# A change to a kernel

A Trainium2 kernel in Tile for eight cores. Each change is traced through the code before it is run; then its result is given, and at the end why.

## The inputs

From the reference program:

~~~python
D_MODEL = 1024
BATCH = 1
SEQ = 1024
DEPTH = 1
A_WIDTH = D_MODEL // 2
A_HEAD = 64
A_HEADS = A_WIDTH // A_HEAD
A_DECAY_RANK = 64
A_ICLR_RANK = 64
A_GATE_RANK = 128
GN_EPS = 64e-5
B_WIDTH = D_MODEL // 2
B_BLOCKS = 8
B_BLOCK = B_WIDTH // B_BLOCKS
CONV_WIDTH = 4
LRU_C = 8.0
IN_COLS = 3 * A_WIDTH + 2 * B_WIDTH + 2 * D_MODEL
N_GROUPS = 4
EXPERTS_PER_GROUP = 8
N_EXPERTS = N_GROUPS * EXPERTS_PER_GROUP
TOP_K = 2
D_EXPERT = 256
EPS = 1e-6
kernel_name = 'hybrid_rwkv7_rglru_hmoe_adaln'
~~~

The reference program's inputs, by name, type and shape, before any split over the cores:

~~~text
x: bfloat16 [1, 1024, 1024]
c: bfloat16 [1, 1024]
w_ada: bfloat16 [1, 1024, 6144]
b_ada: bfloat16 [1, 6144]
g_mix: bfloat16 [1, 1024]
w_in: bfloat16 [1, 1024, 4608]
mu_rkv: bfloat16 [1, 1536]
mu_wag: bfloat16 [1, 3, 1024]
w0: bfloat16 [1, 512]
w1: bfloat16 [1, 1024, 64]
w2: bfloat16 [1, 64, 512]
a0: bfloat16 [1, 512]
a1: bfloat16 [1, 1024, 64]
a2: bfloat16 [1, 64, 512]
g1: bfloat16 [1, 1024, 128]
g2: bfloat16 [1, 128, 512]
k_k: bfloat16 [1, 512]
k_a: bfloat16 [1, 512]
r_k: bfloat16 [1, 8, 64]
lnx_g: bfloat16 [1, 512]
lnx_b: bfloat16 [1, 512]
conv_w: bfloat16 [1, 4, 1, 512]
conv_b: bfloat16 [1, 512]
w_rgate: bfloat16 [1, 8, 64, 64]
b_rgate: bfloat16 [1, 512]
w_igate: bfloat16 [1, 8, 64, 64]
b_igate: bfloat16 [1, 512]
lam: bfloat16 [1, 512]
p_a: bfloat16 [1, 512, 1024]
p_b: bfloat16 [1, 512, 1024]
w_out: bfloat16 [1, 1024, 1024]
g_ffn: bfloat16 [1, 1024]
w_rg: bfloat16 [1, 1024, 4]
b_rg: bfloat16 [1, 4]
w_re: bfloat16 [1, 1024, 32]
b_re: bfloat16 [1, 32]
w1e: bfloat16 [1, 32, 1024, 256]
w3e: bfloat16 [1, 32, 1024, 256]
w2e: bfloat16 [1, 32, 256, 1024]
g_final: bfloat16 [1024]
w_ada_f: bfloat16 [1024, 2048]
b_ada_f: bfloat16 [2048]
~~~

## The kernel

This version passes the check below. Parts that the changes do not touch are left out, as marked.

~~~python
import math
from concourse import mybir
import concourse.bass as bass
from concourse.libnrt import PhysicalAddress
from concourse.replica_groups import get_dma_mask_from_physical, logical_to_physical_core_id
from concourse.kernels.custom_comms.mesh import tile_mesh_alltoall_device, tile_mesh_allgather_device
A = mybir.AluOpType
F = mybir.ActivationFunctionType
BF = mybir.dt.bfloat16
F32 = mybir.dt.float32
I32 = mybir.dt.int32
U32 = mybir.dt.uint32
# ... lines 13 to 276 stand in the diff
        "w0": c1, "a0": c1, "k_k": c1, "k_a": c1, "r_k": (None, ALLC, None), "lnx_g": c1, "lnx_b": c1,
        "conv_w": (None, None, None, ALLC), "conv_b": c1, "b_rgate": c1, "b_igate": c1, "lam": c1,
        "w2": (None, None, ALLC), "a2": (None, None, ALLC), "g2": (None, None, ALLC),
        "w_rgate": (None, ALLC, None, None), "w_igate": (None, ALLC, None, None),
    }
def kernel(tc, ins, outs):
    nc = tc.nc
    V, S, PE, PL, SY = nc.vector, nc.scalar, nc.tensor, nc.gpsimd, nc.sync
    pid = nc.partition_id()
    ins = {k: v[:] for k, v in ins.items()}
    outs = [o[:] for o in outs]
    with tc.sbuf_pool(name="sb", bufs=1) as sb, tc.psum_pool(name="ps", bufs=8) as pp:
        def T(name, shape, dt=F32):
            return sb.tile(shape, dt, name=name, tag=name, offset=OFFS[name])
        ps_n = [0]
        def PS(dt=F32):
            ps_n[0] += 1
            return pp.tile([128, 512 if dt == F32 else 1024], dt, name="ps%d" % ps_n[0], tag="ps")
        H = [slice(0, 64), slice(64, 128)]
        mm = PE.matmul
        with tc.manual_schedule():
# ... lines 298 to 307 left out
            vc = vec_tile("vc", [("c", 8)], SY)
            wa1 = T("wa1", [128, 8, 256], BF)
            wada = ins["w_ada"][0].rearrange("(k p) c -> p k c", p=128)
            S.dma_start(out=wa1[:], in_=wada[:, :, bass.ds(pid * 256, 256)])
            x_sb = T("x_sb", [128, 8, 1024], BF)
# ... lines 313 to 315 left out
            v1a = vec_tile("v1a", [("g_mix", 8), ("b_ada", 48), ("mu_wag", 24)], SY)
            xload(1)
            m1s = T("m1s", [128, 2])
            wv = ins["w_in"][0].rearrange("(k p) c -> p k c", p=128)
            win = T("win", [128, 8, 5, 64], BF)
            wl = T("wl", [128, 8, 256], BF)
# ... lines 322 to 332 left out
            onesf = T("onesf", [128, 128])
            PL.memset(onesf[:], 1.0)
            idf = T("idf", [128, 128])
            PL.affine_select(idf[:], onesf[:], [[-1, 128]], A.is_equal, 0.0, base=0, channel_multiplier=1)
            mhalf = T("mhalf", [128, 8])
            V.memset(mhalf[:], -0.5)
            eps = T("eps", [128, 4])
# ... lines 340 to 343 left out
            dg = T("dg", [128, 1025])
            V.memset(dg[:, 0:1], 0.0)
            xT = T("xT", [128, 8, 1025], BF)
            V.memset(xT[:, :, 0:1], 0.0)
            cur = T("cur", [128, 4, 516])
            V.memset(cur[0:64, :, 0:4], 0.0)
            idb = T("idb", [128, 128], BF)
# ... lines 351 to 356 left out
            vct = T("vct", [128, 8])
# ... lines 358 to 360 left out
            th_c = T("th_c", [128, 8])
            S.activation(th_c[:], vct[:], F.Tanh, scale=0.5)
            ca = T("ca", [128, 8])
            V.scalar_tensor_tensor(ca[:], th_c[:], 1.0, vct[:], A.add, A.mult)
            V.tensor_scalar(ca[:], ca[:], 0.5, None, A.mult)
            chl = T("chl", [128, 8, 2], BF)
            V.tensor_copy(chl[:, :, 0], ca[:])
            V.tensor_tensor(chl[:, :, 1], ca[:], chl[:, :, 0], A.subtract)
            def xtrans(i):
                pt = PS(BF)
# ... lines 371 to 373 left out
            ss = T("ss", [128, 8])
            sqs = T("sqs", [128, 1024])
            sqd = T("sqd", [128, 1024])
# ... lines 377 to 389 left out
            m1t = T("m1t", [128, 4])
# ... lines 391 to 393 left out
            m1g = T("m1g", [128, 8, 2])
            tile_mesh_allgather_device(tc, m1g[:], m1s[:], "R P F -> S P R F", replica_groups=G8)
            late_loads()
            lg = T("lg", [128, 8, 512], BF)
            lctx = tc.collective(replica_groups=G8, shared_outs=[lg[:]], sems=1)
            lcc = lctx.__enter__()
            v2 = T("v2", [18, 64], BF)
# ... lines 401 to 409 left out
            wa2 = T("wa2", [128, 8, 768], BF)
            SY.dma_start(out=wa2[:, :, 0:512], in_=wada[:, :, bass.ds(pid * 512 + 2048, 512)])
            SY.dma_start(out=wa2[:, :, 512:768], in_=ins["w_ada_f"].rearrange("(k p) c -> p k c", p=128)[:, :, bass.ds(pid * 256, 256)])
            wrg = T("wrg", [128, 2, 64], BF)
# ... lines 414 to 416 left out
            w2s = T("w2s", [128, 64], BF)
            SY.dma_start(out=w2s[0:64, :], in_=ins["w2"][0])
            SY.dma_start(out=w2s[64:128, :], in_=ins["a2"][0])
            g2s = T("g2s", [128, 64], BF)
            SY.dma_start(out=g2s[:], in_=ins["g2"][0])
            v1b = vec_tile("v1b", [("g_ffn", 8), ("g_final", 8), ("b_ada_f", 16)], SY)
            wgc = [T("wgc%d" % b, [128, 8, 512], BF) for b in range(4)]
            for b in range(4):
                SY.dma_start(out=wgc[b][:], in_=wv[:, :, 2560 + b * 512:2560 + (b + 1) * 512])
            blk = T("blk", [128, 128])
            PL.memset(blk[:], 0.0)
            PL.memset(blk[0:64, 0:64], 1.0)
# ... lines 429 to 457 stand in the diff
            pv1 = PS(BF)
            PE.transpose(pv1[:, 0:80], v1a[:], idb[0:80, 0:80])
            v1t = T("v1t", [128, 80])
            V.tensor_copy(v1t[:], pv1[:, 0:80])
            for i in range(4):
                xtrans(i)
# ... lines 464 to 476 stand in the diff
            s1 = T("s1", [128, 8])
            V.scalar_tensor_tensor(s1[:], mod1[:, 8:16], 1.0, VC("g_mix"), A.add, A.mult)
            b1hl = T("b1hl", [128, 8, 2], BF)
            V.tensor_copy(b1hl[:, :, 0], b1)
            V.tensor_tensor(b1hl[:, :, 1], b1, b1hl[:, :, 0], A.subtract)
            whi = T("whi", [128, 8, 320], BF)
            wlo = T("wlo", [128, 8, 320], BF)
            def wscale(k, lo, hi):
                wk = win[:, k, lo:hi, :].rearrange("p q c -> p (q c)")
                S.activation(whi[:, k, lo * 64:hi * 64], wk, F.Copy, scale=s1[:, k:k + 1])
                V.scalar_tensor_tensor(wlo[:, k, lo * 64:hi * 64], wk, s1[:, k:k + 1], whi[:, k, lo * 64:hi * 64], A.mult, A.subtract)
# ... lines 488 to 492 left out
            gb = T("gb", [128, 512])
# ... lines 494 to 508 left out
            def ev_mul(q, pq):
                V.tensor_tensor(cur[:, q, 4:516], pq[:], R[:], A.mult)
            def ev_bias(q):
                S.activation(cur[:, q, 4:516], cur[:, q, 4:516], F.Identity, bias=bias[:, q:q + 1])
            def ev_halo(q):
                V.tensor_copy(cur[64:128, q, 0:4], cur[0:64, q, 512:516])
            def evict(q, pq):
                ev_mul(q, pq)
                ev_bias(q)
                ev_halo(q)
# ... lines 519 to 523 left out
            lwF = T("lwF", [128, 8, 256])
            PL.tensor_copy(lwF[:, :, 0:128], wl[:, :, 0:128])
            PL.tensor_copy(lwF[:, :, 128:256], wl[:, :, 128:256])
            rs0 = T("rs0", [128, 8])
            V.tensor_scalar(rs0[:], ss[:], 1.0 / 1024, 1e-6, A.mult, A.add)
            rstd = T("rstd", [128, 8])
# ... lines 530 to 543 left out
            xo = T("xo", [128, 8, 129], BF)
            V.tensor_copy(xo[:], xT[:, :, bass.ds(pid * 128, 129)])
            R = T("R", [128, 512])
            V.tensor_copy(R[:], pR[:])
            Ro = T("Ro", [128, 129])
            V.tensor_copy(Ro[:], pRo[:, 0:129])
            ho = T("ho", [128, 8, 129])
# ... lines 551 to 597 left out
            cv = T("cv", [128, 18])
            V.tensor_copy(cv[:], pv2[:, 0:18])
            CV = lambda n, j=0: cv[:, c2[n] + j:c2[n] + j + 1]
            cx = T("cx", [128, 16])
# ... lines 602 to 604 left out
            mix = T("mix", [128, 3, 512])
            rr_, kk_, vv_ = mix[:, 0, :], mix[:, 1, :], mix[:, 2, :]
            tmqs = {}
            def mix_a(q):
                tmqs[q] = T("tmq%d" % q, [128, 512])
                S.activation(tmqs[q][:], cur[:, q, 4:516], F.Copy, scale=cx[:, q:q + 1])
            def mix_b(q):
                V.scalar_tensor_tensor(mix[:, q, :], cur[:, q, 3:515], CV("mu", q), tmqs[q][:], A.mult, A.add)
            def mixq(q):
                mix_a(q)
                mix_b(q)
            la = T("la", [128, 2, 128])
            lp = T("lp", [128, 2, 2, 128], BF)
# ... lines 618 to 627 left out
            lcc.remote_dma_broadcast_einops(lg[:], lp[:].rearrange("p a b c -> p (a b c)"), remote_sem=lcc.sems[0], repeat="R P F -> S P R F")
            lcc.wait_inc(lcc.sems[0], 16, acquire=[lg[:]])
            lctx.__exit__(None, None, None)
            lgv = lg[:].rearrange("p r (a b c) -> p r a b c", a=2, b=2)
# ... lines 632 to 635 left out
            sqk = T("sqk", [128, 512])
# ... lines 637 to 644 left out
            tl = T("tl", [128, 4])
# ... lines 646 to 652 left out
            lnk = T("lnk", [128, 512])
# ... lines 654 to 656 left out
            V.tensor_tensor(cx[:, 9:10], tl[:, 2:3], tl[:, 3:4], A.add)
            V.tensor_scalar(cx[:, 9:10], cx[:, 9:10], 4.0, None, A.mult)
            hhl = T("hhl", [128, 2, 8, 128], BF)
            V.tensor_copy(hhl[:, 0], ho[:, :, 1:129])
            V.tensor_tensor(hhl[:, 1], ho[:, :, 1:129], hhl[:, 0], A.subtract)
            kkn = T("kkn", [128, 512])
            V.scalar_tensor_tensor(kkn[:], kk_, CV("k_k"), lnk[:], A.mult, A.mult)
            pq2u = project_units(2)
            adv(pq2u, 4)
            evict(3, pq3)
            xc = T("xc", [128, 512])
# ... lines 668 to 677 stand in the diff
                    pgt = PS()
                    for j in range(4):
                        n = 0
                        for k in range(8):
                            for l in range(2):
                                mm(pgt[:, j * 128:(j + 1) * 128], wgc[b][:, k, j * 128:(j + 1) * 128], hhl[:, l, k, :], start=n == 0, stop=n == 15)
                                n += 1
                                if n % 4 == 0:
                                    gdone[b] = (pgt, b * 16 + j * 4 + n // 4)
                                    yield
            gdone = {}
            gu = gate_units()
            def fill(n):
                for _ in range(n):
                    next(gu, None)
            def gate_tanh(b):
                S.activation(tg[:, b * 4:b * 4 + 4, :].rearrange("p a t -> p (a t)"), gdone[b][0][:], F.Tanh, scale=0.5)
            pz, pa, pgg = PS(), PS(), PS()
            for h in range(2):
# ... lines 697 to 707 stand in the diff
            fl = lambda t: t[:].rearrange("p c t -> p (c t)")
            S.activation(fl(lw), pz[:], F.Tanh, scale=0.5, bias=cx[:, 3:4])
            ta = T("ta", [128, 512])
            S.activation(ta[:], pa[:], F.Tanh, scale=0.5, bias=cx[:, 4:5])
# ... lines 712 to 717 stand in the diff
            S.activation(Pi[:], Sc[:], F.Exp, scale=CW)
            S.activation(Pm[:, :, 1:65], Sc[:], F.Exp, scale=-CW)
            gat = T("gat", [128, 512])
            S.copy(gat[:], pgg[:])
            c8 = lambda ap: ap.rearrange("p (c t) -> p c t", c=8)
            kf = T("kf", [128, 512])
# ... lines 724 to 731 stand in the diff
            V.tensor_tensor(ar[:, :, 0, :], c8(kkn[:]), Pm[:, :, 0:64], A.mult)
# ... lines 733 to 739 stand in the diff
            brt = T("brt", [1, 36], BF)
            SY.dma_start(out=brt[:, 0:4], in_=ins["b_rg"])
            SY.dma_start(out=brt[:, 4:36], in_=ins["b_re"])
            hall = nc.dram_tensor("hall", [1024, 1024], BF)
            ybuf = nc.dram_tensor("ybuf", [1024, 1024], BF)
            zer = T("zer", [128, 1024], BF)
            def prod(width, lhs, rhs):
                nb = (8 * width) // 512
                ts = [PS() for _ in range(nb)]
                per = 512 // width
                for c in range(8):
                    for h in range(2):
                        mm(ts[c // per][H[h], (c % per) * width:(c % per + 1) * width], lhs(c, h), rhs(c, h), start=True, stop=True)
                return ts
            bt_l = lambda c, h: bt_[H[h], c, :]
            kt_l = lambda c, h: kt_[H[h], c, :]
            ar_l = lambda c, h: ar[H[h], c, :, :].rearrange("p a t -> p (a t)")
            a_l = lambda c, h: ar[H[h], c, 0, :]
            idh = lambda c, h: idf[H[h], H[h]]
            nidh = lambda c, h: nid[H[h], H[h]]
# ... lines 760 to 816 stand in the diff
            PL.tensor_copy(brf[:], brt[:])
            PL.memset(zer[:], 0.0)
            SY.dma_start(out=ybuf[:].rearrange("(r p) d -> p r d", p=128), in_=zer[:].unsqueeze(1).to_broadcast([128, 8, 1024]))
            onesb = T("onesb", [128, 128], BF)
            PL.memset(onesb[:], 1.0)
            ustr = T("ustr", [128, 128], BF)
            PL.affine_select(ustr[:], onesb[:], [[1, 128]], A.is_gt, 0.0, base=0, channel_multiplier=-1)
            PL.tensor_tensor(ustr[:], ustr[:], onesb[:], A.subtract)
            thr = T("thr", [128, 7])
            PL.iota(thr[:], [[128, 7]], base=128, channel_multiplier=0, allow_small_or_imprecise_dtypes=True)
            io11 = T("io11", [128, 11])
            PL.iota(io11[:], [[128, 11]], base=1, channel_multiplier=0, allow_small_or_imprecise_dtypes=True)
            io128 = T("io128", [128, 128])
            PL.iota(io128[:], [[1, 128]], base=0, channel_multiplier=0, allow_small_or_imprecise_dtypes=True)
            io20 = T("io20", [128, 20])
            PL.iota(io20[:], [[1, 20]], base=0, channel_multiplier=0, allow_small_or_imprecise_dtypes=True)
            vid = T("vid", [128, 8, 2])
            PL.iota(vid[:, :, 0], [[0, 8]], base=0, channel_multiplier=1, allow_small_or_imprecise_dtypes=True)
            PL.iota(vid[:, :, 1], [[128, 8]], base=-4096, channel_multiplier=0, allow_small_or_imprecise_dtypes=True)
            j128 = T("j128", [128, 4, 8])
            PL.iota(j128[:], [[128, 4], [0, 8]], base=1, channel_multiplier=0, allow_small_or_imprecise_dtypes=True)
            jofs = T("jofs", [128, 4])
            PL.iota(jofs[:], [[128, 4]], base=-384, channel_multiplier=0, allow_small_or_imprecise_dtypes=True)
            m018 = T("m018", [128, 4, 8])
            PL.memset(m018[:], 1.0)
            PL.memset(m018[:, :, 0:1], 0.0)
            NX = 5
            xgs = [T("xg%d" % i, [128, 1024], BF) for i in range(NX)]
            for t in xgs:
# ... lines 846 to 851 stand in the diff
            S.activation(ti[:], pg[1][:], F.Tanh, scale=0.5, bias=cx[:, 8:9])
            sv = T("sv", [128, 512])
            V.tensor_scalar(sv[:], tr[:], cx[:, 9:10], cx[:, 9:10], A.mult, A.add)
            V.scalar_tensor_tensor(ti[:], ti[:], 1.0, xc2[:], A.add, A.mult)
            tsv = tr
            S.activation(tsv[:], sv[:], F.Tanh)
            av = T("av", [128, 512])
            S.activation(av[:], sv[:], F.Exp, scale=-1.0)
# ... lines 860 to 922 stand in the diff
                    px = PS()
                    for j in range(4):
                        sel = idb[0:48, j0 + b * 4 + j:j0 + b * 4 + j + 1].to_broadcast([48, 128])
                        mm(px[:, j * 128:(j + 1) * 128], sel, mt[:, 0, :], start=True, stop=dt == BF)
                        if dt == F32:
                            mm(px[:, j * 128:(j + 1) * 128], sel, mt[:, 1, :], start=False, stop=True)
                    S.copy(t[:, b * 512:(b + 1) * 512], px[:])
                return t
            M = T("M", [128, 8, 128])
            fill(2)
            pM = prod(128, sq(T6t), sq(X))
            for b in range(2):
                (S.copy if b else V.tensor_copy)(M[:, b * 4:b * 4 + 4, :], pM[b][:].rearrange("p (c t) -> p c t", c=4))
# ... lines 936 to 941 stand in the diff
                p = PS()
                for c in range(8):
                    for h in range(2):
                        o = p[H[h], c * 64:(c + 1) * 64]
                        mm(o, l1(c, h), r1(c, h), start=True, stop=False)
                        mm(o, l2(c, h), r2(c, h), start=False, stop=True)
                return p
            Psi = T("Psi", [128, 8, 128])
            PL.memset(Psi[:], 0.0)
            V.tensor_tensor(Psi[:, :, 64:128], p8(prod2(sq(Bt), m2_l, sq(Kt), sq(Vt))), Pm[:, :, 64:65].to_broadcast([128, 8, 64]), A.mult)
            rkk = T("rkk", [128, 512])
            V.scalar_tensor_tensor(rkk[:], rr_, CV("r_k"), k2[:], A.mult, A.mult)
            W = tt("W")
            V.tensor_tensor(W[:], p8(prod(64, m1_l, sq(Arb))[0]), ar[:, :, 1, :], A.add)
            Y0 = T("Y0", [128, 512])
            S.copy(Y0[:], prod2(m2_l, sq(Arb), sq(Vt), sq(Ark))[:])
            ysd = T("ysd", [128, 8, 2, 128], BF)
            def ysplit(src, dp, h, lo_eng):
                d = ysd[H[dp], h * 4:h * 4 + 4, :, :]
                s4 = src[H[h], :].rearrange("p (r t) -> p r t", r=4)
                S.copy(d[:, :, 0, :], s4)
                if h == dp:
                    V.tensor_tensor(d[:, :, 1, :], s4, d[:, :, 0, :], A.subtract)
                else:
                    f = T("sh%d%d" % (dp, h), [128, 512])
                    S.copy(f[H[dp], :], src[H[h], :])
                    V.tensor_tensor(d[:, :, 1, :], f[H[dp], :].rearrange("p (r t) -> p r t", r=4), d[:, :, 0, :], A.subtract)
            gl = T("gl", [128, 512])
            S.activation(gl[:], gb[:], F.Gelu_apprx_tanh, bias=bias[:, 4:5])
            gate_tanh(0)
            S.preload_act_table_set("natural_log_exp_and_others")
            St = T("St", [128, 9, 128])
            V.memset(St[:, 0, :], 0.0)
            V.tensor_copy(St[:, 0, 0:64], id2[:])
            pG = PS()
            pY = PS()
            bon = T("bon", [128, 512])
            gg = T("gg", [128, 512])
            gbn = T("gbn", [128, 512])
            Gs = T("Gs", [128, 512])
            H8 = T("H8", [128, 64])
            for c in range(8):
                pc = PS()
# ... lines 985 to 1008 left out
            Y = T("Y", [128, 512])
# ... lines 1010 to 1012 left out
            yb = T("yb", [128, 512])
            V.tensor_tensor(yb[:], hb[:], gl[:], A.mult)
            fill(4)
            ysq = T("ysq", [128, 512])
# ... lines 1017 to 1021 left out
            v1u = T("v1u", [128, 32])
            V.tensor_copy(v1u[:], pvb[:, 0:32])
            mod2 = T("mod2", [128, 48])
# ... lines 1025 to 1031 left out
            mt = T("mt", [48, 2, 128], BF)
# ... lines 1033 to 1037 left out
            mm(pvr[:], blk[:], ysq[:], start=True, stop=True)
            lv = T("lv", [128, 512])
            S.activation(lv[:], pvr[:], F.Ln, scale=1.0 / 64, bias=eps[:, 2:3])
            S.activation(lv[:], lv[:], F.Exp, scale=-0.5)
            S.preload_act_table_set("exp_and_others")
            V.tensor_tensor(yc[:], yc[:], lv[:], A.mult)
            ya = T("ya", [128, 512])
            V.tensor_tensor(ya[:], yc[:], gbn[:], A.add)
            ysplit(ya, 0, 1, None)
            ysplit(ya, 0, 0, None)
            yrv = T("yrv", [128, 8, 256], BF)
            tile_mesh_alltoall_device(tc, yrv[:], ysd[:].rearrange("p r a t -> p r (a t)"), replica_groups=G8)
            fill(64)
            for b in range(1, 4):
                gate_tanh(b)
            g1row = bcast("g1row", 0, F32)
            wrs = T("wrs", [128, 8, 36])
            PL.tensor_tensor(wrs[:], wrf[:], mod2[:, 16:24].unsqueeze(2).to_broadcast([128, 8, 36]), A.mult)
            prb = PS()
            for k in range(8):
                mm(prb[:, 0:36], mod2[:, 8 + k:9 + k].to_broadcast([128, 128]), wrf[:, k, :], start=k == 0, stop=False)
            mm(prb[:, 0:36], onesf[0:1, :], brf[:], start=False, stop=True)
            rbias = T("rbias", [128, 36])
            V.tensor_copy(rbias[:], prb[:, 0:36])
            S.preload_act_table_set("natural_log_exp_and_others")
            mgg = T("mg", [128, 2, 8, 128])
            mg, mgb = mgg[:, 0], mgg[:, 1]
            mhl = T("mhl", [128, 2, 8, 128], BF)
# ... lines 1066 to 1083 left out
            x1t = T("x1t", [128, 1024])
# ... lines 1085 to 1093 left out
            sq2 = T("sq2", [128, 1024])
            fs = T("fs", [128, 8])
# ... lines 1096 to 1117 left out
            lm = T("lm", [128, 32])
# ... lines 1119 to 1123 left out
            b2row = bcast("b2row", 8, BF)
            s2row = bcast("s2row", 16, BF)
# ... lines 1126 to 1178 left out
            tile_f = T("tile_f", [128, 8])
# ... lines 1180 to 1301 left out
            with tc.collective(replica_groups=G8, shared_outs=[ev[:]], sems=2) as cc:
                for n in range(2):
                    for arm in tc.SwitchCoreId([mybir.EngineType.Pool], n=128):
                        r, ph = route(arm)
                        if r:
                            to = PhysicalAddress.from_phys(ph(0), node_id=arm.node_id_4)
                            for m in ((0, 1) if n == 0 else ()):
                                cc.remote_dma(ev[:, m, r - 1, :], fo[m][:], remote_sem=cc.sems[m], pid=to.pnc, routing_id=to.rid,
                                              dma_engine_mask=get_dma_mask_from_physical(ph(r), ph(0)))
                        else:
                            total = sum(bin(get_dma_mask_from_physical(ph(q), ph(0))).count("1") for q in range(1, 8))
                            if n == 0:
                                cc.wait_entry_barrier(synchronizes=[ev[:]])
                            cc.wait_inc(cc.sems[n], total, acquire=[ev[:, n]])
# ... lines 1316 to 1318 left out
~~~

## The check

Each version is built for the chip and then run in the instruction-level simulator with its race detector on. The run must end, and the outputs must be finite and agree with the reference within bounds. A version can fail by a data race, a semaphore race, a deadlock, NaN or inf, wrong values, a read of memory that it has not written, or a refusal by the build. The simulator fills memory that was never written with NaN and refuses most reads of bytes that still belong to an earlier tile. Tile gives a tile its slot at its first write; tiles of one tag take their slots in the order in which the code first writes them, while other ready work may be reordered; a deadlock over slots is found when the kernel is built.

## Change 1, to the kernel above

~~~diff
--- before.py
+++ after.py
@@ -13,264 +13,259 @@
 ALLC = ("core_a", "core_b", "hbm")
 G8 = [list(range(8))]
 CW = 0.5 * math.exp(-0.5)
-OFFS = {'Aak': 20512,
- 'Arb': 166944,
- 'Ark': 168992,
- 'Bt': 177184,
- 'FT': 171040,
- 'Gs': 140288,
- 'H8': 88576,
- 'Kt': 179232,
+OFFS = {'Aak': 129024,
+ 'Arb': 177824,
+ 'Ark': 188064,
+ 'Bt': 192160,
+ 'FT': 174624,
+ 'Gs': 170528,
+ 'H8': 188064,
+ 'Kt': 186016,
  'Lh': 32768,
- 'M': 129024,
- 'N': 148480,
- 'No32': 162848,
- 'No64': 164896,
- 'Nt': 160800,
- 'Pa': 195616,
- 'Pb': 160800,
- 'Pi': 61536,
- 'Pm': 150528,
- 'Psi': 146432,
- 'Q0': 193568,
- 'Q1': 197664,
- 'Q2': 171040,
- 'Qt0': 195616,
- 'Qt1': 199712,
- 'Qt2': 146432,
- 'R': 146432,
- 'Ro': 30816,
- 'Sc': 28736,
- 'St': 81920,
- 'T1': 171040,
- 'T1t': 173088,
- 'T2': 201760,
- 'T3': 160800,
- 'T4': 173088,
- 'T5': 148480,
- 'T5t': 197664,
- 'T6t': 162848,
- 'Tt2': 148480,
- 'Tt3': 129024,
- 'Tt4': 193568,
- 'Vt': 175136,
- 'W': 86528,
- 'X': 142336,
- 'Y': 152608,
- 'Y0': 158752,
- 'ar': 138240,
- 'av': 131072,
- 'b16': 81504,
- 'b1hl': 127136,
- 'b2row': 36864,
- 'b32': 142336,
- 'bb': 28736,
- 'bias': 211104,
- 'blk': 208032,
- 'bon': 129024,
- 'bq': 146432,
- 'brf': 210336,
- 'brt': 25216,
- 'bt0': 62304,
- 'bt1': 62816,
- 'bt_': 53344,
- 'btmp': 28992,
- 'bu0': 62560,
- 'bu1': 63072,
+ 'M': 139264,
+ 'Ntf': 131072,
+ 'P16': 2048,
+ 'P32': 145408,
+ 'P4': 2048,
+ 'P64': 196256,
+ 'P8': 10240,
+ 'Pi': 36928,
+ 'Pm': 168448,
+ 'Psi': 129024,
+ 'R': 147456,
+ 'Ro': 14400,
+ 'Sc': 8192,
+ 'St': 163840,
+ 'T1': 6144,
+ 'T16': 157696,
+ 'T1t': 8192,
+ 'T32': 181920,
+ 'T4': 36928,
+ 'T8': 6144,
+ 'Tt16': 139264,
+ 'Tt32': 165888,
+ 'Tt4': 0,
+ 'Tt64': 183968,
+ 'Tt8': 8192,
+ 'Vt': 170528,
+ 'W': 161792,
+ 'X': 161792,
+ 'Y': 186016,
+ 'Y0': 183968,
+ 'ar': 133120,
+ 'av': 165888,
+ 'b1hl': 95584,
+ 'b2row': 38912,
+ 'bb': 6144,
+ 'bias': 203424,
+ 'blk': 198304,
+ 'bon': 177824,
+ 'bq': 131072,
+ 'brf': 203040,
+ 'brt': 41600,
+ 'bt_': 12288,
+ 'btmp': 12576,
  'c4': 44032,
- 'ca': 37216,
- 'cen': 133632,
- 'chl': 181280,
- 'csum': 38912,
- 'cur': 45088,
- 'cv': 210752,
- 'cwa': 43008,
- 'cws': 50240,
- 'cwt': 44288,
- 'cwv': 44160,
- 'cx': 31808,
- 'dg': 114688,
- 'dl': 20544,
+ 'ca': 20736,
+ 'cen': 199328,
+ 'chl': 154880,
+ 'csum': 36864,
+ 'cur': 28672,
+ 'cv': 202336,
+ 'cwa': 40960,
+ 'cws': 66688,
+ 'cwt': 44160,
+ 'cwv': 44032,
+ 'cx': 203360,
+ 'dg': 80992,
+ 'dl': 80992,
  'eg': 36864,
- 'eid': 38912,
- 'eidi': 50304,
- 'eps': 211072,
- 'ev': 16384,
- 'fo0': 38912,
- 'fo1': 39936,
- 'fs': 102400,
+ 'eid': 34912,
+ 'eidi': 66560,
+ 'eps': 203008,
+ 'ev': 0,
+ 'fo0': 35840,
+ 'fo1': 34816,
+ 'fs': 87328,
  'fsq': 30720,
- 'g1row': 126976,
+ 'g1row': 116736,
  'g2row': 32768,
- 'g2s': 143744,
- 'gat': 154656,
- 'gb': 152608,
- 'gbn': 138240,
+ 'g2s': 140416,
+ 'gat': 190112,
+ 'gb': 194208,
+ 'gbn': 135168,
  'gbs': 33184,
- 'gc': 36960,
- 'ge': 36864,
+ 'gc': 36000,
+ 'ge': 34816,
  'gf': 33152,
- 'gg': 131072,
- 'gl': 156704,
- 'gq': 32896,
- 'h2b': 40960,
+ 'gg': 133120,
+ 'gl': 159744,
+ 'gq': 32768,
+ 'h2b': 41984,
  'h2t': 32768,
- 'hb': 203808,
- 'heT0': 49152,
- 'heT1': 49664,
- 'hhl': 134144,
- 'hin': 211200,
- 'ho': 16416,
- 'id2': 209376,
- 'idb': 208864,
- 'idf': 207520,
- 'idx': 50176,
- 'io11': 210944,
- 'io128': 133120,
- 'io20': 210848,
- 'j128': 210496,
- 'jofs': 211168,
- 'k2': 156704,
- 'kf': 18464,
- 'kkn': 22592,
- 'kt_': 18464,
- 'la': 26688,
- 'lane': 35968,
- 'lg': 53344,
- 'lm': 44032,
- 'lnb': 160800,
- 'lnk': 20544,
- 'lp': 30784,
+ 'hb': 181920,
+ 'heT0': 66048,
+ 'heT1': 65536,
+ 'hhl': 149504,
+ 'hin': 167936,
+ 'ho': 8192,
+ 'id2': 201440,
+ 'idb': 201952,
+ 'idf': 200160,
+ 'idx': 66624,
+ 'io11': 203456,
+ 'io128': 198816,
+ 'io20': 203264,
+ 'j128': 202208,
+ 'jofs': 203552,
+ 'k2': 159744,
+ 'kf': 2048,
+ 'kkn': 0,
+ 'kt_': 14336,
+ 'la': 4096,
+ 'lane': 36032,
+ 'lg': 68704,
+ 'lm': 44288,
+ 'lnb': 196256,
+ 'lnk': 38976,
+ 'lp': 12320,
  'lt': 40960,
- 'lv': 86016,
- 'lw': 18464,
- 'lwF': 61536,
- 'm01': 140288,
- 'm018': 210624,
- 'm1g': 63328,
- 'm1s': 61792,
- 'm1t': 36896,
- 'm2g': 210144,
- 'm2s': 65536,
- 'm2t': 4096,
- 'm4': 44288,
- 'mNb': 142592,
- 'mT32': 143104,
- 'mT64': 143360,
- 'mTR': 80480,
- 'mTb': 142848,
- 'mg': 81920,
- 'mhalf': 81888,
- 'mhl': 90112,
- 'minc': 81248,
- 'mix': 122880,
- 'mk': 138240,
- 'mlow': 61792,
- 'mod1': 127008,
- 'mod2': 140288,
- 'mt': 133632,
- 'mup': 62048,
- 'nid': 79968,
+ 'lv': 83968,
+ 'lw': 2048,
+ 'lwF': 129024,
+ 'm01': 137216,
+ 'm018': 202880,
+ 'm1g': 43584,
+ 'm1s': 42048,
+ 'm1t': 20480,
+ 'm2g': 202432,
+ 'm2s': 49152,
+ 'm2t': 0,
+ 'm4': 44160,
+ 'mL16': 43328,
+ 'mL2': 139904,
+ 'mL32': 42304,
+ 'mL4': 43072,
+ 'mL8': 42048,
+ 'mP16': 153600,
+ 'mP32': 154368,
+ 'mP4': 139648,
+ 'mP64': 167936,
+ 'mP8': 139264,
+ 'mT2': 140160,
+ 'mg': 100352,
+ 'mhalf': 95712,
+ 'mhl': 108544,
+ 'minc': 154624,
+ 'mix': 81920,
+ 'mk': 93312,
+ 'mlow': 42816,
+ 'mod1': 95488,
+ 'mod2': 158208,
+ 'mt': 157696,
+ 'mup': 145408,
+ 'negs': 42304,
+ 'nid': 153856,
  'oh': 32768,
- 'onesb': 209632,
- 'onesf': 207008,
+ 'onesb': 202624,
+ 'onesf': 200672,
  'pab': 32768,
- 'rbias': 131072,
- 'rcv': 0,
- 'rkk': 160800,
- 'rs0': 127168,
- 'rstd': 127200,
+ 'rbias': 87168,
+ 'rcv': 14336,
+ 'rkk': 157696,
+ 'rs0': 95616,
+ 'rstd': 95648,
  'rt': 44416,
  'rv': 34816,
- 's1': 127104,
- 's2row': 38912,
- 'sc_': 32768,
- 'sdat': 35712,
- 'sfrow': 36864,
- 'sge': 32896,
- 'sh01': 131072,
- 'sh10': 83968,
- 'shrow': 34816,
- 'slot': 33024,
- 'sq2': 98304,
- 'sqd': 134144,
- 'sqk': 22592,
- 'sqs': 122912,
- 'ss': 127072,
- 'ssum': 35712,
- 'sv': 2048,
+ 's1': 95680,
+ 's2row': 36864,
+ 'sc_': 33024,
+ 'sdat': 35520,
+ 'sfrow': 40960,
+ 'sge': 32768,
+ 'sh01': 129024,
+ 'sh10': 86016,
+ 'shrow': 36864,
+ 'slot': 32896,
+ 'sq2': 81920,
+ 'sqd': 85120,
+ 'sqk': 2048,
+ 'sqs': 76896,
+ 'ss': 95552,
+ 'ssum': 35520,
+ 'sv': 129024,
  't8': 44480,
- 'ta': 24640,
- 'tg': 114688,
- 'th0': 47104,
+ 'ta': 10240,
+ 'tg': 88064,
+ 'th0': 45056,
  'th1': 48128,
- 'th_c': 37184,
- 'thr': 211136,
- 'ti': 129024,
- 'tile_f': 36000,
- 'tl': 27712,
- 'tmq0': 24640,
- 'tmq1': 20544,
- 'tmq2': 22560,
- 'toh': 35520,
- 'tr': 0,
- 'ustr': 209888,
- 'v1a': 61536,
- 'v1b': 209120,
- 'v1t': 208544,
- 'v1u': 88064,
- 'v2': 81760,
- 'v2d': 28736,
+ 'th_c': 20768,
+ 'thr': 203520,
+ 'ti': 145408,
+ 'tile_f': 35968,
+ 'tl': 7168,
+ 'tmq0': 5120,
+ 'tmq1': 0,
+ 'tmq2': 12288,
+ 'toh': 35712,
+ 'tr': 157696,
+ 'ustr': 201184,
+ 'v1a': 42560,
+ 'v1b': 201696,
+ 'v1t': 199840,
+ 'v1u': 129024,
+ 'v2': 95360,
+ 'v2d': 12320,
  'vals': 35904,
- 'vc': 36896,
- 'vct': 37152,
- 'vid': 211008,
+ 'vc': 20480,
+ 'vct': 20800,
+ 'vid': 203200,
  'w13': 0,
- 'w2a': 65536,
- 'w2s': 143616,
- 'wa1': 32800,
- 'wa2': 32800,
- 'wgc0': 81920,
- 'wgc1': 90112,
- 'wgc2': 98304,
- 'wgc3': 106496,
- 'whi': 74848,
- 'win': 69728,
- 'wl': 118816,
- 'wlo': 129024,
- 'wout': 49152,
- 'wrf': 205856,
- 'wrg': 80992,
- 'wrs': 138240,
- 'wrt': 24640,
+ 'w2a': 49152,
+ 'w2s': 139520,
+ 'wa1': 16384,
+ 'wa2': 16384,
+ 'wgc0': 112640,
+ 'wgc1': 96256,
+ 'wgc2': 104448,
+ 'wgc3': 120832,
+ 'whi': 63584,
+ 'win': 36928,
+ 'wl': 89216,
+ 'wlo': 42048,
+ 'wout': 65536,
+ 'wrf': 176672,
+ 'wrg': 168192,
+ 'wrs': 86016,
+ 'wrt': 41024,
  'x1T': 32768,
- 'x1t': 94208,
- 'xT': 0,
- 'x_sb': 16416,
- 'xc': 24640,
- 'xc2': 26688,
- 'xch': 16416,
- 'xg0': 181280,
- 'xg1': 183328,
- 'xg2': 185376,
- 'xg3': 187424,
- 'xg4': 189472,
- 'xgT0': 38912,
- 'xgT1': 40960,
- 'xm0': 24640,
- 'xm1': 114688,
- 'xm2': 118784,
- 'xo': 28736,
- 'xown': 191520,
- 'ya': 88064,
- 'yb': 162848,
+ 'x1t': 96256,
+ 'xT': 47168,
+ 'x_sb': 0,
+ 'xc': 4096,
+ 'xc2': 174624,
+ 'xch': 141312,
+ 'xg0': 172576,
+ 'xg1': 147456,
+ 'xg2': 179872,
+ 'xg3': 137216,
+ 'xg4': 155648,
+ 'xgT0': 46080,
+ 'xgT1': 38912,
+ 'xm0': 0,
+ 'xm1': 4096,
+ 'xm2': 76896,
+ 'xo': 12320,
+ 'xown': 153600,
+ 'ya': 131072,
+ 'yb': 139264,
  'yc': 81920,
- 'yrv': 122880,
- 'ysd': 142336,
- 'ysq': 164896,
- 'yt0': 43008,
- 'yt1': 45056,
- 'zer': 158752}
+ 'yrv': 112640,
+ 'ysd': 143360,
+ 'ysq': 141312,
+ 'yt0': 34816,
+ 'yt1': 43008,
+ 'zer': 143360}
 def input_shard_spec():
     c1 = (None, ALLC)
     return {
@@ -429,29 +424,27 @@
             PL.memset(blk[64:128, 64:128], 1.0)
             nid = T("nid", [128, 128])
             id2 = T("id2", [128, 64])
+            negs = T("negs", [128, 64])
+            PL.memset(negs[:], -1.0)
             mlow = T("mlow", [128, 64])
             mup = T("mup", [128, 64])
             minc = T("minc", [128, 64])
             for h in range(2):
-                PL.affine_select(mlow[H[h], :], onesf[H[h], 0:64], [[-1, 64]], A.is_gt, 0.0, base=0, channel_multiplier=1)
-                PL.affine_select(mup[H[h], :], onesf[H[h], 0:64], [[1, 64]], A.is_gt, 0.0, base=0, channel_multiplier=-1)
+                PL.affine_select(mlow[H[h], :], negs[H[h], :], [[-1, 64]], A.is_gt, 0.0, base=0, channel_multiplier=1)
+                PL.affine_select(mup[H[h], :], negs[H[h], :], [[1, 64]], A.is_gt, 0.0, base=0, channel_multiplier=-1)
                 PL.affine_select(minc[H[h], :], onesf[H[h], 0:64], [[1, 64]], A.is_ge, 0.0, base=0, channel_multiplier=-1)
-            b16 = T("b16", [128, 4, 16])
-            b32 = T("b32", [128, 2, 32])
+            mL = {64: mlow}
+            for k in (2, 4, 8, 16, 32):
+                mL[k] = T("mL%d" % k, [128, 64])
+                for h in range(2):
+                    PL.affine_select(mL[k][H[h], :].rearrange("p (a b) -> p a b", b=k), mlow[H[h], :].rearrange("p (a b) -> p a b", b=k), [[k, 64 // k], [0, k]], A.is_ge, 0.0, base=k - 1, channel_multiplier=-1)
+            mT2 = T("mT2", [128, 64])
             for h in range(2):
-                t1 = T("bt%d" % h, [128, 4, 16])
-                PL.affine_select(t1[H[h], :, :], onesf[H[h], 0:64].rearrange("p (a b) -> p a b", a=4), [[-16, 4], [0, 16]], A.is_ge, 0.0, base=0, channel_multiplier=1)
-                PL.affine_select(b16[H[h], :, :], t1[H[h], :, :], [[16, 4], [0, 16]], A.is_ge, 0.0, base=15, channel_multiplier=-1)
-                t2 = T("bu%d" % h, [128, 2, 32])
-                PL.affine_select(t2[H[h], :, :], onesf[H[h], 0:64].rearrange("p (a b) -> p a b", a=2), [[-32, 2], [0, 32]], A.is_ge, 0.0, base=0, channel_multiplier=1)
-                PL.affine_select(b32[H[h], :, :], t2[H[h], :, :], [[32, 2], [0, 32]], A.is_ge, 0.0, base=31, channel_multiplier=-1)
-            b16f = b16[:].rearrange("p a b -> p (a b)")
-            b32f = b32[:].rearrange("p a b -> p (a b)")
-            mNb = T("mNb", [128, 64])
-            mTb = T("mTb", [128, 64])
-            mT32 = T("mT32", [128, 64])
-            mT64 = T("mT64", [128, 64])
-            mTR = T("mTR", [128, 2, 64])
+                PL.affine_select(mT2[H[h], :].rearrange("p (a b) -> p a b", b=2), mup[H[h], :].rearrange("p (a b) -> p a b", b=2), [[-2, 32], [0, 2]], A.is_ge, 0.0, base=0, channel_multiplier=1)
+            mP = {}
+            for k in (64, 32, 16, 8, 4):
+                mP[k] = T("mP%d" % k, [128, 64])
+                PL.tensor_tensor(mP[k][:], mL[k][:], mL[k // 2][:], A.subtract)
             m01 = T("m01", [128, 8, 64])
             PL.memset(m01[:], 1.0)
             PL.memset(m01[:, :, 0:1], 0.0)
@@ -464,13 +457,6 @@
             V.tensor_scalar(nid[:], idf[:], -1.0, None, A.mult)
             V.tensor_copy(id2[0:64, :], idf[0:64, 0:64])
             V.tensor_copy(id2[64:128, :], idf[64:128, 64:128])
-            V.scalar_tensor_tensor(mNb[:], mlow[:], -1.0, b16f, A.mult, A.mult)
-            V.scalar_tensor_tensor(mTb[:], mup[:], -1.0, b16f, A.mult, A.mult)
-            V.scalar_tensor_tensor(mT32[:], mup[:], -1.0, b32f, A.mult, A.mult)
-            V.scalar_tensor_tensor(mT64[:], mup[:], -1.0, mT32[:], A.mult, A.subtract)
-            V.tensor_tensor(mT32[:], mT32[:], mTb[:], A.subtract)
-            V.tensor_scalar(mTR[:, 0, :], mup[:], -1.0, None, A.mult)
-            V.tensor_copy(mTR[:, 1, :], minc[:])
             mod1 = T("mod1", [128, 16])
             V.tensor_tensor(mod1[:], m1g[:].rearrange("p r f -> p (r f)"), VCA("b_ada", 0, 16), A.add)
             b1 = mod1[:, 0:8]
@@ -668,10 +654,7 @@
             xc2 = T("xc2", [128, 512])
             V.tensor_scalar(xc[:], cur[:, 3, 4:516], CV("conv", 3), CV("conv_b"), A.mult, A.add)
             V.scalar_tensor_tensor(xc2[:], cur[:, 3, 3:515], CV("conv", 2), xc[:], A.mult, A.add)
-            V.scalar_tensor_tensor(xc[:], cur[:, 3, 2:514], CV("conv", 1), xc2[:], A.mult, A.add)
-            V.scalar_tensor_tensor(xc2[:], cur[:, 3, 1:513], CV("conv", 0), xc[:], A.mult, A.add)
             xch = T("xch", [128, 2, 512], BF)
-            S.copy(xch[:, 0, :], xc2[:])
             tg = T("tg", [128, 16, 128])
             def gate_units():
                 for b in range(4):
@@ -697,11 +680,10 @@
                 for l in range(2):
                     rr = slice(h * 4, h * 4 + 4)
                     mm(pz[H[h], :], w2s[0:64, :], lgv[0:64, rr, l, 0, :], start=l == 0, stop=l == 1)
-            for h in range(2):
-                for l in range(2):
-                    rr = slice(h * 4, h * 4 + 4)
-                    mm(pa[H[h], :], w2s[64:128, :], lgv[64:128, rr, l, 0, :], start=l == 0, stop=l == 1)
-                    mm(pgg[H[h], :], g2s[:], lgv[:, rr, l, 1, :], start=l == 0, stop=l == 1)
+            for pt, wt, a, lo, hi in ((pa, w2s, 0, 64, 128), (pgg, g2s, 1, 0, 128)):
+                for h in range(2):
+                    for l in range(2):
+                        mm(pt[H[h], :], wt[lo:hi, :], lgv[lo:hi, h * 4:h * 4 + 4, l, a, :], start=l == 0, stop=l == 1)
             pq2 = adv(pq2u, 4)
             pq4u = project_units(4)
             lw = T("lw", [128, 8, 64])
@@ -712,6 +694,8 @@
             V.tensor_scalar(lw[:], lw[:], 1.0, None, A.add)
             Sc = T("Sc", [128, 8, 64])
             V.tensor_tensor_scan(fl(Sc), m01[:].rearrange("p c t -> p (c t)"), fl(lw), 0.0, A.mult, A.add)
+            bb = T("bb", [128, 512])
+            V.scalar_tensor_tensor(bb[:], ta[:], 1.0, kkn[:], A.add, A.mult)
             Pm = T("Pm", [128, 8, 65])
             V.memset(Pm[:, :, 0:1], 1.0)
             Pi = T("Pi", [128, 8, 64])
@@ -724,8 +708,6 @@
             PL.tensor_scalar(kf[:], ta[:], cx[:, 5:6], cx[:, 6:7], A.mult, A.add)
             k2 = T("k2", [128, 512])
             PL.tensor_tensor(k2[:], kk_, kf[:], A.mult)
-            bb = T("bb", [128, 512])
-            V.scalar_tensor_tensor(bb[:], ta[:], 1.0, kkn[:], A.add, A.mult)
             bt_ = T("bt_", [128, 8, 64])
             V.scalar_tensor_tensor(bt_[:], c8(bb[:]), 0.5, Pi[:], A.mult, A.mult)
             ar = T("ar", [128, 8, 2, 64])
@@ -733,7 +715,6 @@
             V.tensor_tensor(ar[:, :, 1, :], c8(rr_), Pm[:, :, 1:65], A.mult)
             kt_ = T("kt_", [128, 8, 64])
             V.tensor_tensor(kt_[:], c8(k2[:]), Pi[:], A.mult)
-            V.tensor_tensor(xch[:, 1, :], xc2[:], xch[:, 0, :], A.subtract)
             wrt = T("wrt", [128, 8, 36], BF)
             SY.dma_start(out=wrt[:, :, 0:4], in_=ins["w_rg"][0].rearrange("(k p) c -> p k c", p=128))
             SY.dma_start(out=wrt[:, :, 4:36], in_=ins["w_re"][0].rearrange("(k p) c -> p k c", p=128))
@@ -760,57 +741,72 @@
             m8 = lambda m: m[:].unsqueeze(1).to_broadcast([128, 8, 64])
             p8 = lambda p: p[:].rearrange("p (c t) -> p c t", c=8)
             sq = lambda t: (lambda c, h: t[H[h], c, :])
+            def tt(name):
+                return T(name, [128, 8, 64])
+            m4 = lambda m: m[:].unsqueeze(1).to_broadcast([128, 4, 64])
+            B4 = [slice(0, 4), slice(4, 8)]
             pN = prod(64, a_l, bt_l)[0]
-            N = T("N", [128, 8, 64])
-            V.tensor_tensor(N[:], p8(pN), m8(mNb), A.mult)
             pTR = prod(128, bt_l, ar_l)
-            Nt = T("Nt", [128, 8, 64])
-            No32 = T("No32", [128, 8, 64])
-            No64 = T("No64", [128, 8, 64])
-            Arb = T("Arb", [128, 8, 64])
-            Aak = T("Aak", [128, 8, 64])
-            Ark = T("Ark", [128, 8, 64])
-            m4 = lambda m: m[:].unsqueeze(1).to_broadcast([128, 4, 64])
+            pTRv = [p[:].rearrange("p (c a t) -> p c a t", c=4, a=2) for p in pTR]
+            T1, T1t, Ntf, Arb = tt("T1"), tt("T1t"), tt("Ntf"), tt("Arb")
+            V.tensor_tensor(T1[:], p8(pN), m8(mL[2]), A.mult)
+            V.tensor_tensor(T1[:], T1[:], m8(id2), A.add)
             for b in range(2):
-                p4 = pTR[b][:].rearrange("p (c a t) -> p c a t", c=4, a=2)
-                V.tensor_tensor(Nt[:, b * 4:b * 4 + 4, :], p4[:, :, 0, :], m4(mTb), A.mult)
-                V.tensor_tensor(No32[:, b * 4:b * 4 + 4, :], p4[:, :, 0, :], m4(mT32), A.mult)
-                V.tensor_tensor(No64[:, b * 4:b * 4 + 4, :], p4[:, :, 0, :], m4(mT64), A.mult)
-                V.tensor_tensor(Arb[:, b * 4:b * 4 + 4, :], p4[:, :, 1, :], m4(minc), A.mult)
-            T1 = T("T1", [128, 8, 64])
-            T1t = T("T1t", [128, 8, 64])
-            V.tensor_tensor(T1[:], N[:], m8(id2), A.add)
-            V.tensor_tensor(T1t[:], Nt[:], m8(id2), A.add)
+                S.copy(Ntf[:, B4[b], :], pTRv[b][:, :, 0, :])
+            for b in range(2):
+                V.tensor_tensor(T1t[:, B4[b], :], pTRv[b][:, :, 0, :], m4(mT2), A.mult)
+            V.tensor_tensor(T1t[:], T1t[:], m8(id2), A.add)
             pKR = prod(128, kt_l, ar_l)
-            mneg = mTR[:, 0, :]
-            for b in range(2):
-                p4 = pKR[b][:].rearrange("p (c a t) -> p c a t", c=4, a=2)
-                V.tensor_tensor(Aak[:, b * 4:b * 4 + 4, :], p4[:, :, 0, :], mneg.unsqueeze(1).to_broadcast([128, 4, 64]), A.mult)
-                V.tensor_tensor(Ark[:, b * 4:b * 4 + 4, :], p4[:, :, 1, :], m4(minc), A.mult)
-            Vt = T("Vt", [128, 8, 64])
-            Bt = T("Bt", [128, 8, 64])
-            Kt = T("Kt", [128, 8, 64])
+            pKRv = [p[:].rearrange("p (c a t) -> p c a t", c=4, a=2) for p in pKR]
+            Aak, Ark = tt("Aak"), tt("Ark")
+            Vt, Bt, Kt = tt("Vt"), tt("Bt"), tt("Kt")
             X = T("X", [128, 8, 128])
             v8 = vv_.rearrange("p (c t) -> p c t", c=8)
+            def lev_p(k, Tc):
+                P = tt("P%d" % k)
+                V.tensor_tensor(P[:], p8(prod(64, sq(Ntf), sq(Tc))[0]), m8(mP[k]), A.mult)
+                return P
+            def lev_t(k, P, Tc, Tt):
+                Tn = Tc
+                if k < 64:
+                    Tn = tt("T%d" % k)
+                    V.tensor_tensor(Tn[:], p8(prod(64, sq(Tt), sq(P))[0]), Tc[:], A.add)
+                Ttn = tt("Tt%d" % k)
+                V.tensor_tensor(Ttn[:], p8(prod(64, sq(P), sq(Tt))[0]), Tt[:], A.add)
+                return Tn, Ttn
+            Tc, Tt = T1, T1t
+            P = lev_p(4, Tc)
+            for b in range(2):
+                V.tensor_tensor(Arb[:, B4[b], :], pTRv[b][:, :, 1, :], m4(minc), A.mult)
             S.copy(Bt[:], p8(prod(64, bt_l, idh)[0]))
+            Tc, Tt = lev_t(4, P, Tc, Tt)
+            P = lev_p(8, Tc)
+            ev_mul(2, pq2)
+            ev_bias(2)
             S.copy(Kt[:], p8(prod(64, kt_l, idh)[0]))
+            ev_halo(2)
+            mix_a(2)
+            Tc, Tt = lev_t(8, P, Tc, Tt)
+            for b in range(2):
+                V.tensor_tensor(Aak[:, B4[b], :], pKRv[b][:, :, 0, :], m4(mup), A.mult)
+            P = lev_p(16, Tc)
+            mix_b(2)
             S.copy(X[:, :, 0:64], p8(prod(64, a_l, nidh)[0]))
-            evict(2, pq2)
-            mixq(2)
+            for b in range(2):
+                V.tensor_tensor(Ark[:, B4[b], :], pKRv[b][:, :, 1, :], m4(minc), A.mult)
             pq4 = adv(pq4u, 8)
+            Tc, Tt = lev_t(16, P, Tc, Tt)
+            V.scalar_tensor_tensor(xc[:], cur[:, 3, 2:514], CV("conv", 1), xc2[:], A.mult, A.add)
+            V.scalar_tensor_tensor(xc2[:], cur[:, 3, 1:513], CV("conv", 0), xc[:], A.mult, A.add)
+            P = lev_p(32, Tc)
             V.tensor_tensor(gb[:], pq4[:], R[:], A.mult)
-            fill(4)
+            S.copy(xch[:, 0, :], xc2[:])
+            V.tensor_tensor(xch[:, 1, :], xc2[:], xch[:, 0, :], A.subtract)
             S.copy(Vt[:], p8(prod(64, lambda c, h: v8[H[h], c, :], idh)[0]))
-            pg = [PS(), PS()]
-            for j in range(2):
-                for h in range(2):
-                    for l in range(2):
-                        mm(pg[j][H[h], :], wrg[H[h], j, :], xch[H[h], l, :], start=l == 0, stop=l == 1)
             pm2 = PS()
             for i in range(6):
                 for k in range(8):
                     mm(pm2[:, 2 * i:2 * i + 2], wa2[:, k, i * 128:(i + 1) * 128], chl[:, k, :], start=k == 0, stop=k == 7)
-            S.copy(X[:, :, 64:128], p8(prod(64, sq(Aak), sq(Vt))[0]))
             wrf = T("wrf", [128, 8, 36])
             PL.tensor_copy(wrf[:], wrt[:])
             brf = T("brf", [1, 36])
@@ -846,6 +842,35 @@
                 PL.memset(t[:], 0.0)
             cen = T("cen", [128, 128])
             V.scalar_tensor_tensor(cen[:], blk[:], -1.0 / 64, idf[:], A.mult, A.add)
+            m2t = T("m2t", [128, 12])
+            V.tensor_copy(m2t[:], pm2[:, 0:12])
+            m2v = m2t[:].rearrange("p (a b) -> p a b", b=2)
+            m2s = T("m2s", [128, 6])
+            V.tensor_tensor(m2s[:], m2v[:, :, 0], m2v[:, :, 1], A.add)
+            m2g = T("m2g", [128, 8, 6])
+            tile_mesh_allgather_device(tc, m2g[:], m2s[:], "R P F -> S P R F", replica_groups=G8)
+            pab = T("pab", [128, 8, 1024], BF)
+            SY.dma_start(out=pab[0:64, :, :], in_=ins["p_a"][0].rearrange("(r c) d -> c r d", c=64))
+            SY.dma_start(out=pab[64:128, :, :], in_=ins["p_b"][0].rearrange("(r c) d -> c r d", c=64))
+            wout = T("wout", [128, 8, 1024], BF)
+            SY.dma_start(out=wout[:], in_=ins["w_out"][0].rearrange("(k p) c -> p k c", p=128))
+            w13 = T("w13", [128, 4, 8, 512], BF)
+            w2a = T("w2a", [128, 4, 2, 1024], BF)
+            for j in range(4):
+                SY.dma_start(out=w13[:, j, :, 0:256], in_=ins["w1e"][0][bass.ds(pid + 8 * j, 1)].rearrange("o (k p) f -> p (o k) f", p=128))
+                SY.dma_start(out=w13[:, j, :, 256:512], in_=ins["w3e"][0][bass.ds(pid + 8 * j, 1)].rearrange("o (k p) f -> p (o k) f", p=128))
+                SY.dma_start(out=w2a[:, j], in_=ins["w2e"][0][bass.ds(pid + 8 * j, 1)].rearrange("o (k p) f -> p (o k) f", p=128))
+            xown = T("xown", [128, 1024], BF)
+            SY.dma_start(out=xown[:], in_=ins["x"][0, bass.ds(pid * 128, 128), :])
+            Tc, Tt = lev_t(32, P, Tc, Tt)
+            pg = [PS(), PS()]
+            for j in range(2):
+                for h in range(2):
+                    for l in range(2):
+                        mm(pg[j][H[h], :], wrg[H[h], j, :], xch[H[h], l, :], start=l == 0, stop=l == 1)
+            P = lev_p(64, Tc)
+            S.copy(X[:, :, 64:128], p8(prod(64, sq(Aak), sq(Vt))[0]))
+            _, T6t = lev_t(64, P, Tc, Tt)
             tr = T("tr", [128, 512])
             ti = T("ti", [128, 512])
             S.activation(tr[:], pg[0][:], F.Tanh, scale=0.5, bias=cx[:, 7:8])
@@ -860,63 +885,6 @@
             bq = T("bq", [128, 512])
             V.tensor_tensor(bq[:], av[:], av[:], A.mult)
             V.scalar_tensor_tensor(bq[:], bq[:], 1.0, tsv[:], A.add, A.mult)
-            m2t = T("m2t", [128, 12])
-            V.tensor_copy(m2t[:], pm2[:, 0:12])
-            m2v = m2t[:].rearrange("p (a b) -> p a b", b=2)
-            m2s = T("m2s", [128, 6])
-            V.tensor_tensor(m2s[:], m2v[:, :, 0], m2v[:, :, 1], A.add)
-            m2g = T("m2g", [128, 8, 6])
-            tile_mesh_allgather_device(tc, m2g[:], m2s[:], "R P F -> S P R F", replica_groups=G8)
-            fill(4)
-            pab = T("pab", [128, 8, 1024], BF)
-            SY.dma_start(out=pab[0:64, :, :], in_=ins["p_a"][0].rearrange("(r c) d -> c r d", c=64))
-            SY.dma_start(out=pab[64:128, :, :], in_=ins["p_b"][0].rearrange("(r c) d -> c r d", c=64))
-            wout = T("wout", [128, 8, 1024], BF)
-            SY.dma_start(out=wout[:], in_=ins["w_out"][0].rearrange("(k p) c -> p k c", p=128))
-            w13 = T("w13", [128, 4, 8, 512], BF)
-            w2a = T("w2a", [128, 4, 2, 1024], BF)
-            for j in range(4):
-                SY.dma_start(out=w13[:, j, :, 0:256], in_=ins["w1e"][0][bass.ds(pid + 8 * j, 1)].rearrange("o (k p) f -> p (o k) f", p=128))
-                SY.dma_start(out=w13[:, j, :, 256:512], in_=ins["w3e"][0][bass.ds(pid + 8 * j, 1)].rearrange("o (k p) f -> p (o k) f", p=128))
-                SY.dma_start(out=w2a[:, j], in_=ins["w2e"][0][bass.ds(pid + 8 * j, 1)].rearrange("o (k p) f -> p (o k) f", p=128))
-            xown = T("xown", [128, 1024], BF)
-            SY.dma_start(out=xown[:], in_=ins["x"][0, bass.ds(pid * 128, 128), :])
-            def tt(name):
-                return T(name, [128, 8, 64])
-            Q, Qt, Tc, Tt = N, Nt, T1, T1t
-            for j in range(4):
-                if j < 3:
-                    Q2, Q2t = tt("Q%d" % j), tt("Qt%d" % j)
-                    S.copy(Q2[:], p8(prod(64, sq(Qt), sq(Q))[0]))
-                    S.copy(Q2t[:], p8(prod(64, sq(Q), sq(Qt))[0]))
-                if j:
-                    Tn, Ttn = tt("T%d" % (j + 1)), tt("Tt%d" % (j + 1))
-                    V.tensor_tensor(Tn[:], p8(prod(64, sq(Qt), sq(Tc))[0]), Tc[:], A.add)
-                    V.tensor_tensor(Ttn[:], p8(prod(64, sq(Q), sq(Tt))[0]), Tt[:], A.add)
-                    Tc, Tt = Tn, Ttn
-                if j == 1:
-                    lnb = T("lnb", [128, 512])
-                    S.preload_act_table_set("natural_log_exp_and_others")
-                    S.activation(lnb[:], bq[:], F.Ln, bias=eps[:, 1:2])
-                    S.activation(lnb[:], lnb[:], F.Exp, scale=0.5)
-                    V.scalar_tensor_tensor(ti[:], ti[:], 0.5, lnb[:], A.mult, A.mult)
-                    hb = T("hb", [128, 512])
-                    V.tensor_tensor_scan(hb[0:64, :], av[0:64, :], ti[0:64, :], 0.0, A.mult, A.add)
-                    hin = T("hin", [128, 1])
-                    V.tensor_copy(hin[64:128, :], hb[0:64, 511:512])
-                    V.tensor_tensor_scan(hb[64:128, :], av[64:128, :], ti[64:128, :], hin[64:128, :], A.mult, A.add)
-                Q, Qt = Q2, Q2t
-            Pa = tt("Pa")
-            S.copy(Pa[:], p8(prod(64, sq(No32), sq(Tc))[0]))
-            T5, T5t = tt("T5"), tt("T5t")
-            fill(2)
-            V.tensor_tensor(T5[:], p8(prod(64, sq(Tt), sq(Pa))[0]), Tc[:], A.add)
-            V.tensor_tensor(T5t[:], p8(prod(64, sq(Pa), sq(Tt))[0]), Tt[:], A.add)
-            Pb = tt("Pb")
-            S.copy(Pb[:], p8(prod(64, sq(No64), sq(T5))[0]))
-            fill(2)
-            T6t = tt("T6t")
-            V.tensor_tensor(T6t[:], p8(prod(64, sq(Pb), sq(T5t))[0]), T5t[:], A.add)
             def bcast(name, j0, dt):
                 t = T(name, [128, 1024], dt)
                 for b in range(2):
@@ -936,6 +904,16 @@
             fill(2)
             m1_l = lambda c, h: M[H[h], c, 0:64]
             m2_l = lambda c, h: M[H[h], c, 64:128]
+            lnb = T("lnb", [128, 512])
+            S.preload_act_table_set("natural_log_exp_and_others")
+            S.activation(lnb[:], bq[:], F.Ln, bias=eps[:, 1:2])
+            S.activation(lnb[:], lnb[:], F.Exp, scale=0.5)
+            V.scalar_tensor_tensor(ti[:], ti[:], 0.5, lnb[:], A.mult, A.mult)
+            hb = T("hb", [128, 512])
+            V.tensor_tensor_scan(hb[0:64, :], av[0:64, :], ti[0:64, :], 0.0, A.mult, A.add)
+            hin = T("hin", [128, 1])
+            V.tensor_copy(hin[64:128, :], hb[0:64, 511:512])
+            V.tensor_tensor_scan(hb[64:128, :], av[64:128, :], ti[64:128, :], hin[64:128, :], A.mult, A.add)
             FT = tt("FT")
             V.tensor_tensor(FT[:], p8(prod(64, m1_l, sq(Bt))[0]), m8(id2), A.add)
             def prod2(l1, r1, l2, r2):
~~~

### Trace

1. The hunks, in the diff's order.
 - OFFS: nearly every SBUF offset moves; old mask and squaring names go, new ones enter (`negs`, `mL*`, `mP*`, `mT2`, `Ntf`, `P4..P64`, `T8..T32`, `Tt8..Tt64`).
 - Mask building: -1 valued `mlow`/`mup`, block masks `mL[k]`, `mT2`, differences `mP[k]`, all on gpsimd.
 - Vector lines building `mNb`, `mTb`, `mT32`, `mT64`, `mTR` go.
 - Two conv lines and the `xch` copy move later.
 - The `pa`/`pgg` matmul loop is split by tile.
 - `bb` moves up; the `xch[:, 1, :]` subtract moves later.
 - The triangular inverse becomes doubling levels (`lev_p`, `lev_t`); a `fill(4)` goes.
 - The m2 allgather and weight loads move up, without their `fill(4)`.
 - The Q/T loop, `Pa`, `Pb` and two `fill(2)` go; `lnb`/`hb` move below `M`.

2. Masks. Is `mL[k]` the lower part of the k-blocks? The select keeps `k*a - p + k-1 >= 0`, that is p <= k*a+k-1, and `mlow` already needs p > column >= k*a, so p lies in block a. For k=2, a=0 only (p=1, column 0) remains, valued -1. For k=32, a=1, p runs to 63. `mT2` keeps p >= 2a with column > p, so only row 2a, column 2a+1. `mP[4] = mL[4] - mL[2]` is the off-diagonal 2x2 quarter, and `mP[64]` takes rows 32..63, columns 0..31, from `mL[64]`, which is `mlow`. All are filled before their readers.

3. Does the unmasked `Ntf` spoil the levels? `lev_p` forms N times Tc, then masks with `mP[k]`. Tc is block diagonal with blocks of k/2, so the kept quarter is N21*T11 and nothing else enters it. `lev_t` adds T22*N21*T11 to T, which is the exact block inverse. First trip k=4 starts from `T1 = I + N*mL[2]`; middle k=16 takes 8-blocks to 16; last k=64 builds only `Tt64`, because `Tn = Tc` there. `Aak` now uses `m4(mup)`, where `mup` is already -1, the same sign as the old `mneg`. The arithmetic closes.

4. Overlaps among short-lived masks. `negs` and `mL32` both start at 42304, 256 bytes each. The last reader of `negs` is the `mup` select; `mL[32]` is written last in the k loop, on the same engine and as a new tile, so the release precedes it. `wlo` spans 42048 to 47168 and covers `mL8`, `mlow`, `mL4`, `mL16`; their last reads are the `mP` subtractions, above `wscale`. `mL2` at 139904 lies outside. `Tt16` spans 139264 to 141312, over `mP8`, `mP4`, `mL2`, `mT2`, `w2s` and `g2s`; it is written in `lev_t(16)`, after `lev_p(8)`, `T1t` and the `pa`/`pgg` matmuls. `P32` at 145408 lies on `mup`, whose last read is `Aak`, placed before `lev_p(16)`. `xown` at 153600 covers `mP16`, `nid`, `mP32`, `minc` and `chl`; each is read above the `xown` DMA line. These close by Tile's release tracking.

5. PSUM slots, tag `ps`, 8 buffers. Around `lev_p(4)` the live tiles are `pTR` two, `pKR` two, `pq2` one, and one product: six, perhaps seven if `pq4` has begun. `pTR` ends at `Arb`, `pKR` at `Ark`. Later `pm2`, two `pg`, `px` or a level product come to at most five. The first write of each tile finds a slot without waiting on a later line. No cycle appears.

6. Operands. New vector products take one PSUM input and one SBUF mask each, as in `V.tensor_tensor(P[:], p8(prod(...)[0]), m8(mP[k]), A.mult)`. The Trainium skill's PSUM page allows VectorE at most one tensor input from PSUM, and that holds. `Ntf` is evacuated by ScalarE, and gpsimd touches only SBUF masks. Legal.

7. Moved reads. `xch[:, 0, :]` is copied from `xc2` after both moved conv lines, the subtract follows, and the `pg` matmuls come after `lev_t(32)`. `mix_b(2)` precedes the `Vt` product, which precedes `X[:, :, 64:128]`. `bb` reads `ta` and `kkn`, both written above. `m2t` reads `pm2`, whose matmuls stand above. `lnb` reads `bq`, and `eps` is old. Each has its writer first.

8. The removed fills. Who writes the gate tile before `gate_tanh(0)` reads it? The generator runs four column groups j, each 8 k-steps by 2 halves, 16 matmuls, and yields when `n % 4 == 0`. That is 4 yields per j and 16 per b. `gate_tanh(b)` reads `gdone[b][0][:]`, all 512 columns, so 16 units must precede `gate_tanh(0)`.
 Before the change: `fill(4)` before `Vt`, `fill(4)` after the allgather, `fill(2)` after `Pa`, `fill(2)` after `Pb`, `fill(2)` before `pM`, `fill(2)` after `M`. 4+4+2+2+2+2 = 16, exactly one gate tile.
 After the change: the first four are deleted and no added line calls `fill`. Left are `fill(2)` before `pM` and `fill(2)` after `M`: 4 units.

9. Can another line supply the missing 12? Between `gu = gate_units()` and `gate_tanh(0)` every line is printed or stands in a hunk. `prod`, `prod2`, `bcast`, `lev_p` and `lev_t` contain no `fill`. `adv` is defined in lines left out; the old sum reaching exactly 16 from the visible calls leaves no sign of hidden ones. The next printed calls, `fill(4)` after `yb` and `fill(64)`, stand after the read.

10. The state at the read. Units 1 to 4 cover j=0, n=4, 8, 12, 16: columns 0:128 are written. Unit 5, the first of j=1, has not been issued, so columns 128:512 of `pgt` have no write under that tile. `gdone[0]` exists, as `(pgt, 4)`, so Python raises nothing. `S.activation(tg[:, 0:4, :]..., gdone[0][0][:], F.Tanh, scale=0.5)` then reads 384 columns whose bytes are left from earlier `ps` tiles in that bank. Tile's dependencies order the activation only after writes already traced; the later matmuls come as successors. The same holds on every schedule.

11. Weighing. Levels, masks, offsets and PSUM count close on the printed lines. The certain fault is the gate read of columns 128:512, still belonging to an earlier tile of the bank. It is met as soon as `gate_tanh(0)` executes, before any output could differ. The simulator is expected to refuse that read; wrong gate values would be the second possibility only if it did not.

Verdict before the run: it reads memory that it has not written, or goes out of bounds (chance of passing: 4 in 100).

### Result

The version read memory that it had not written, or went out of bounds.

~~~text
concourse.bass_interp.WorkerFailure: Worker process crashed during simulation: 5 (exit code 1), 7 (exit code 1), 8 (exit code 1)
Worker 5 raised RuntimeError: Attempt to read data for psum tensor ps54_1483 (id: 54) accessed memory that's potentially conflicting with
- ps40_1110 (line 289, id: 40)
(The other workers' errors are in this exception's `raised`, and on stderr.)
~~~

## Trying a fix

Steps 8 to 10 found this fault. The refused psum tensor ps54 is likely the `pgt` of b=0, and ps40 likely an earlier product in that bank; line 289 is likely the allocation in `PS`. A repair can supply the twelve missing units before `gate_tanh(0)`.

~~~diff
--- before.py
+++ after.py
@@ -898,9 +898,9 @@
                 return t
             M = T("M", [128, 8, 128])
-            fill(2)
+            fill(8)
             pM = prod(128, sq(T6t), sq(X))
             for b in range(2):
                 (S.copy if b else V.tensor_copy)(M[:, b * 4:b * 4 + 4, :], pM[b][:].rearrange("p (c t) -> p c t", c=4))
-            fill(2)
+            fill(8)
             m1_l = lambda c, h: M[H[h], c, 0:64]
             m2_l = lambda c, h: M[H[h], c, 64:128]
~~~

The two calls now give 8 + 8 = 16 units, so all 512 columns of the first gate tile are written before its Tanh. Its first write keeps its place, and no PSUM tile is added. It also ends the reads of `wgc0` before `yrv` takes 112640 to 116736. What remains is a second fault in later, left-out lines over the new offsets; that weighs little. Chance of passing: 88 in 100.

The patched version passed the check.

The run confirms that twelve more units before `gate_tanh(0)` end the refused read; the patched version was not run on a chip. The patch cures the fault. It gives up nothing of the inverse, but puts the restored matmuls in two groups of eight units instead of spreading them. One added `fill(12)` just before `gate_tanh(0)` should serve as well, but was not run. Neither of the two changed calls was tested alone; each supplies only six of the twelve.

## Why change 1 failed

The rule that decides is the simulator's: most reads of bytes that still belong to an earlier tile are refused, this tanh's among them. Before the change, six `fill` calls, from the one before the `Vt` product to the one after `M`, kept it, with exactly as many units as one gate tile takes and none to spare.

A chip would be harmed: the code order makes the tanh take stale PSUM values for three quarters of gate block 0, and no later printed line rewrites that part of `tg`. That is not run.

The trace in hindsight. The forecast was right. Steps 8 to 10 decided it and hold; step 8's sum before the change recounts correctly.

Step 4 holds where it says "each is read above the `xown` DMA line" of the tiles under `xown`. The last reads are `mP16` in `lev_p(16)`, `nid` in the first `X` product, `minc` in `Ark`, `mP32` in `lev_p(32)` and `chl` in the `pm2` matmuls, all above that line.

Step 5's slot count rests partly on `adv` and `project_units`, which are left out; the pass of the patched version bears out that the slots, the offsets and the level arithmetic work. Step 9 inferred that `adv` holds no hidden `fill`; the refusal fits that.

To carry over. When a change deletes or moves lines that advance a generator of background matmuls, recount its steps up to each reader of the PSUM tile it fills, against the columns that reader takes.
